# A change to a kernel

A Trainium2 kernel in raw Bass for eight cores. Each change is traced through the code before it is run; then its result is given, and at the end why.

## The inputs

From the reference program:

~~~python
D_MODEL = 1024
BATCH = 8
SEQ = 4096
DEPTH = 1
DA_HEADS = 4
DA_HEAD_DIM = 64
DA_V_DIM = 2 * DA_HEAD_DIM
DA_WIDTH = DA_HEADS * DA_V_DIM
QK_WIDTH = DA_HEADS * 2 * DA_HEAD_DIM
FT_GROUPS = 4
FT_GROUP_DIM = 128
FT_WIDTH = FT_GROUPS * FT_GROUP_DIM
MIX_WIDTH = DA_WIDTH + FT_WIDTH
IN_PROJ_WIDTH = 2 * QK_WIDTH + DA_WIDTH + FT_WIDTH
D_FF = 2816
CONV_WIDTH = 3
Q_BLOCK = 128
EPS = 1e-6
SUBLN_EPS = 1e-5
def setup_inputs(seed: int = 0) -> dict:
    key = jax.random.key(seed)
    ks = jax.random.split(key, 16)
    f32 = jnp.float32
    nrm = lambda k, shape, s: (jax.random.normal(k, shape, f32) * s)
    return {
        "x": jax.random.normal(ks[0], (BATCH, SEQ, D_MODEL), f32),
        "g_mix": 1.0 + nrm(ks[1], (DEPTH, D_MODEL), 0.02),
        "w_in": nrm(ks[2], (DEPTH, D_MODEL, IN_PROJ_WIDTH), D_MODEL ** -0.5),
        "lambda_q1": nrm(ks[3], (DEPTH, DA_HEAD_DIM), 0.1),
        "lambda_k1": nrm(ks[4], (DEPTH, DA_HEAD_DIM), 0.1),
        "lambda_q2": nrm(ks[5], (DEPTH, DA_HEAD_DIM), 0.1),
        "lambda_k2": nrm(ks[6], (DEPTH, DA_HEAD_DIM), 0.1),
        "g_subln": 1.0 + nrm(ks[7], (DEPTH, DA_V_DIM), 0.02),
        "w_ft": nrm(ks[8], (DEPTH, FT_GROUPS, FT_GROUP_DIM, FT_GROUP_DIM), FT_GROUP_DIM ** -0.5),
        "w_out": nrm(ks[9], (DEPTH, MIX_WIDTH, D_MODEL), MIX_WIDTH ** -0.5),
        "g_ffn": 1.0 + nrm(ks[10], (DEPTH, D_MODEL), 0.02),
        "w_up": nrm(ks[11], (DEPTH, D_MODEL, 2 * D_FF), D_MODEL ** -0.5),
        "w_conv": nrm(ks[12], (DEPTH, CONV_WIDTH, 2 * D_FF), CONV_WIDTH ** -0.5),
        "b_conv": nrm(ks[13], (DEPTH, 2 * D_FF), 0.01),
        "w_down": nrm(ks[14], (DEPTH, D_FF, D_MODEL), D_FF ** -0.5),
        "g_final": 1.0 + nrm(ks[15], (D_MODEL,), 0.02),
    }
~~~

## The kernel

This version passes the check below. Parts that the changes do not touch are left out, as marked.

~~~python
import math
from contextlib import ExitStack
import numpy as np
import concourse.bass as bass
import concourse.mybir as mybir
from concourse.bass_utils import run_bass_kernel_spmd
F32 = mybir.dt.float32
BF16 = mybir.dt.bfloat16
F16 = mybir.dt.float16
I32 = mybir.dt.int32
AF = mybir.ActivationFunctionType
ALU = mybir.AluOpType
AX = mybir.AxisListType
S_LEN = 4096
D = 1024
NT = S_LEN // 128
KC = D // 128
NH = 4
DFF = 2816
NCH = DFF // 128
EPS = 1e-6
SUBLN_EPS = 1e-5
LAMBDA_INIT = 0.8 - 0.6 * math.exp(0.0)
SLOPES = [2.0 ** (-8.0 * (h + 1) / NH) for h in range(NH)]
PI_IN = 3.1415925
FT_NORM = 1.0 / math.sqrt(4096.0 * 128.0)
def build_program():
    nc = bass.Bass("TRN2", target_bir_lowering=False, dynamic_dma_scratch_size=8192)
    def dr(n, shp, dt=F32, kind="ExternalInput"):
        return nc.dram_tensor(n, shp, dt, kind=kind).ap()
# ... lines 31 to 44 left out
    wup_s = nc.dram_tensor("wup_s", [NCH, 128, 2 * KC * 128], BF16).ap()
    y_s = nc.dram_tensor("y_s", [64, 128, 512], BF16).ap()
    with ExitStack() as st:
        def sb(name, shape, dt, stack=st):
            return stack.enter_context(nc.sbuf_tensor(name, shape, dt))
        def sem(name):
            return st.enter_context(nc.semaphore(name))
        mixT = sb("mixT", [128, 8, S_LEN], BF16)
        ident = sb("ident", [128, 128], BF16)
        gsub = sb("gsub", [128, 128], F32)
        wcv = sb("wcv", [128, 4, 2 * NCH], F32)
        lams = sb("lams", [128, 8], F32)
        nbias = sb("nbias", [128, 1], F32)
        pt = st.enter_context(nc.psum_tensor("pt", [128, 1024], BF16))
        pa = st.enter_context(nc.psum_tensor("pa", [128, 1024], F32))
        pb = st.enter_context(nc.psum_tensor("pb", [128, 1024], F32))
        pc = st.enter_context(nc.psum_tensor("pc", [128, 1536], F32))
        win_sb = mixT[:, 0:4, :].rearrange("p a (b n) -> p (a b) n", n=2048)
        s_iota0, s_const, s_lam, s_lame = sem("w_iota"), sem("w_const"), sem("w_lam"), sem("w_lame")
        s_wupc, s_wcv = sem("w_upcast"), sem("w_conv")
        N_CONST = 5 * 16
        with ExitStack() as phab:
            QT = sb("QT", [128, NH, S_LEN], BF16, phab)
            KT = sb("KT", [128, NH, S_LEN], BF16, phab)
            VA = sb("VA", [128, NT, NH, 129], BF16, phab)
            with ExitStack() as ph:
                NX = 3
                xt = [sb("xt%d" % i, [128, D], F32, ph) for i in range(NX)]
                xn = [sb("xn%d" % i, [128, D], BF16, ph) for i in range(2)]
                junk = sb("junkA", [128, D], BF16, ph)
                ssq = sb("ssqA", [128, 4], F32, ph)
                gmix = sb("gmix", [128, D], F32, ph)
                iota_i = sb("iota_i", [128, 128], I32, ph)
                lamt = sb("lamt", [128, 4, 64], F32, ph)
                hT = [sb("hT%d" % i, [128, KC, 512], BF16, ph) for i in range(2)]
                s_x = [sem("a_x%d" % i) for i in range(NX)]
                s_win = [sem("a_win%d" % i) for i in range(4)]
# ... lines 82 to 86 left out
                NSP = NT // 4
                def on_scalar(oi):
                    return oi < 8 and oi % 2 == 0
                def evicted(n):
                    sp, oi = divmod(n, 12)
                    if on_scalar(oi):
                        return s_evA, 4 * sp + oi // 2 + 1
                    return s_evD, 8 * sp + (oi // 2 + 1 if oi < 8 else oi - 8 + 5)
                def a_sync(e):
                    def load_x(t):
                        if t >= NX:
                            e.wait_ge(s_xn, t - NX + 1)
                        e.dma_start(out=xt[t % NX][:], in_=x_d[t * 128:(t + 1) * 128, :]).then_inc(s_x[t % NX], 16)
# ... lines 100 to 102 left out
                    load_x(2)
                    e.dma_start(out=gsub[:], in_=gsub_d.partition_broadcast(128)).then_inc(s_const, 16)
                    for i, ld in enumerate((lq1_d, lk1_d, lq2_d, lk2_d)):
                        e.dma_start(out=lamt[:, i, :], in_=ld.partition_broadcast(128)).then_inc(s_const, 16)
                    for t in range(3, NT):
                        load_x(t)
                def a_pool(e):
                    e.iota(iota_i[:], pattern=[[1, 128]], base=0, channel_multiplier=-1).then_inc(s_iota0, 1)
                    wsrc = win_d.rearrange("(k p) n -> p k n", p=128)
                    for q, c0 in ((2, 1024), (0, 0), (1, 512), (3, 1536)):
                        e.dma_start(out=win_sb[:, :, c0:c0 + 512], in_=wsrc[:, :, c0:c0 + 512]).then_inc(s_win[q], 16)
                    e.memset(VA[:, :, :, 128:129], 1.0)
                    usrc = wup_d.rearrange("(k p) (a i c) -> k a p i c", p=128, a=2, c=128)
                    udst = wup_s.rearrange("i p (a k c) -> k a p i c", a=2, k=KC)
                    e.wait_ge(s_xn, 4)
                    for kc in range(KC):
                        for a in range(2):
                            e.dma_start(out=udst[kc, a], in_=usrc[kc, a]).then_inc(s_wupc, 16)
                def a_tensor(e):
                    e.wait_ge(s_ident, 1)
                    for sp in range(NSP + 1):
                        for tt in range(4):
                            t = sp * 4 + tt
                            if sp < NSP:
# ... lines 127 to 129 left out
                                for kc in range(KC):
                                    ins = e.transpose(pt[:, kc * 128:(kc + 1) * 128], xn[t % 2][:, kc * 128:(kc + 1) * 128], ident[:])
                                ins.then_inc(s_tr, 1)
                            if sp > 0:
                                hs = (sp - 1) % 2
                                for oi in range(tt * 3, tt * 3 + 3):
# ... lines 136 to 138 left out
                                    if oi == 0:
                                        e.wait_ge(s_hT, 4 * sp)
                                    if sp == 1 and oi % 4 == 0:
                                        e.wait_ge(s_win[(0, 1, 3)[oi // 4]], 16)
                                    if n >= 3:
                                        e.wait_ge(*evicted(n - 3))
                                    for kc in range(KC):
                                        ins = e.matmul(pc[:, bank * 512:(bank + 1) * 512], lhsT=win_sb[:, kc, col0:col0 + 128], rhs=hT[hs][:, kc, :], start=(kc == 0), stop=(kc == KC - 1))
                                    ins.then_inc(s_proj, 1)
                            if sp < NSP:
                                pv = pa if t % 2 == 0 else pb
# ... lines 150 to 154 left out
                                for kc in range(KC):
                                    ins = e.matmul(pv[:, 0:512], lhsT=hT[sp % 2][:, kc, tt * 128:(tt + 1) * 128], rhs=win_sb[:, kc, 1024:1536], start=(kc == 0), stop=(kc == KC - 1))
                                ins.then_inc(s_v, 1)
                def a_scalar(e):
                    def statistics(t):
                        c = t % 4
                        e.wait_ge(s_x[t % NX], 16 * (t // NX + 1))
                        if t >= 4:
                            e.wait_ge(s_xn, t - 3)
                        e.activation(out=junk[:], in_=xt[t % NX][:], func=AF.Square, accum_out=ssq[:, c:c + 1]).then_inc(s_sq, 1)
                        e.wait_ge(s_var, t + 1)
                        e.activation(out=ssq[:, c:c + 1], in_=ssq[:, c:c + 1], func=AF.Ln).then_inc(s_ln, 1)
                        e.wait_ge(s_ln, t + 1)
                        e.activation(out=ssq[:, c:c + 1], in_=ssq[:, c:c + 1], func=AF.Exp, scale=-0.5).then_inc(s_rstd, 1)
                    statistics(0)
                    for sp in range(NSP + 1):
                        for tt in range(4):
                            t = sp * 4 + tt
                            if t + 1 < NT:
                                statistics(t + 1)
                            if sp < NSP:
                                e.wait_ge(s_tr, t + 1)
                                if tt == 0 and sp >= 2:
                                    e.wait_ge(s_proj, 12 * (sp - 1))
                                e.activation(out=hT[sp % 2][:, :, tt * 128:(tt + 1) * 128], in_=pt[:].rearrange("p (k n) -> p k n", k=KC), func=AF.Copy).then_inc(s_hT, 1)
                            if sp > 0:
                                for oi in range(tt * 3, tt * 3 + 3):
                                    n = (sp - 1) * 12 + oi
                                    if on_scalar(oi):
                                        e.wait_ge(s_proj, n + 1)
                                        dst = (QT, KT)[oi // 4]
                                        e.activation(out=dst[:, oi % 4, (sp - 1) * 512:sp * 512], in_=pc[:, n % 3 * 512:(n % 3 + 1) * 512], func=AF.Copy).then_inc(s_evA, 1)
                    e.wait_ge(s_lam, 4)
                    e.activation(out=lams[:, 2:4], in_=lams[:, 0:2], func=AF.Exp).then_inc(s_lame, 1)
                def a_vector(e):
                    def scaled(t):
                        c = t % 4
                        e.wait_ge(s_sq, t + 1)
                        e.tensor_scalar(out=ssq[:, c:c + 1], in0=ssq[:, c:c + 1], scalar1=1.0 / D, scalar2=EPS, op0=ALU.mult, op1=ALU.add).then_inc(s_var, 1)
                        e.wait_ge(s_rstd, t + 1)
                        if t >= 2:
                            e.wait_ge(s_tr, t - 1)
                        e.scalar_tensor_tensor(out=xn[t % 2][:], in0=xt[t % NX][:], scalar=ssq[:, c:c + 1], in1=gmix[:], op0=ALU.mult, op1=ALU.mult).then_inc(s_xn, 1)
                    e.memset(nbias[:], -PI_IN)
                    e.wait_ge(s_iota0, 1)
                    e.tensor_single_scalar(out=ident[:], in_=iota_i[:], scalar=0, op=ALU.is_equal).then_inc(s_ident, 1)
                    e.wait_ge(s_gm, 16)
                    scaled(0)
                    for sp in range(NSP + 1):
                        for tt in range(4):
                            t = sp * 4 + tt
                            if t + 1 < NT:
                                scaled(t + 1)
                            if sp > 0:
                                for oi in range(tt * 3, tt * 3 + 3):
                                    n = (sp - 1) * 12 + oi
                                    if not on_scalar(oi):
                                        e.wait_ge(s_proj, n + 1)
                                        src = pc[:, n % 3 * 512:(n % 3 + 1) * 512]
                                        cols = slice((sp - 1) * 512, sp * 512)
                                        dst = QT[:, oi % 4, cols] if oi < 4 else KT[:, oi % 4, cols] if oi < 8 else mixT[:, 4 + oi % 4, cols]
                                        e.tensor_copy(out=dst, in_=src).then_inc(s_evD, 1)
                            if sp < NSP:
                                e.wait_ge(s_v, t + 1)
                                pv = pa if t % 2 == 0 else pb
                                e.tensor_copy(out=VA[:, t, :, 0:128], in_=pv[:, 0:512].rearrange("p (h v) -> p h v", h=NH)).then_inc(s_vev, 1)
                    e.wait_ge(s_const, N_CONST)
                    e.tensor_scalar(out=gsub[:], in0=gsub[:], scalar1=1.0 - LAMBDA_INIT, scalar2=None, op0=ALU.mult)
                    e.tensor_tensor(out=lamt[:, 0, :], in0=lamt[:, 0, :], in1=lamt[:, 1, :], op=ALU.mult).then_inc(s_lam, 1)
                    e.tensor_tensor(out=lamt[:, 2, :], in0=lamt[:, 2, :], in1=lamt[:, 3, :], op=ALU.mult).then_inc(s_lam, 1)
                    e.wait_ge(s_lam, 1)
                    e.reduce_sum(out=lams[:, 0:1], in_=lamt[:, 0, :], axis=AX.X).then_inc(s_lam, 1)
                    e.wait_ge(s_lam, 2)
                    e.reduce_sum(out=lams[:, 1:2], in_=lamt[:, 2, :], axis=AX.X).then_inc(s_lam, 1)
                    e.wait_ge(s_lame, 1)
                    e.scalar_tensor_tensor(out=lams[:, 4:5], in0=lams[:, 3:4], scalar=-LAMBDA_INIT, in1=lams[:, 2:3], op0=ALU.add, op1=ALU.subtract)
                with nc.Block(no_gpsimd_drain=True) as block:
                    block.sync(a_sync)
                    block.gpsimd(a_pool)
                    block.tensor(a_tensor)
                    block.scalar(a_scalar)
                    block.vector(a_vector)
            with ExitStack() as ph:
                Rcol = sb("Rcol", [128, 60], I32, ph)
                colb = sb("colb", [128, NH, 60], F32, ph)
                R2 = sb("R2", [128, 4], I32, ph)
                R2f = sb("R2f", [128, 4], F32, ph)
                fpm = sb("fpm", [128, NH, 2, 4], F32, ph)
                Qr = sb("Qr", [128, 512], F32, ph)
                Qi = sb("Qi", [128, 512], I32, ph)
                Ti = sb("Ti", [128, 512], I32, ph)
                Tf = sb("Tf", [128, 512], F32, ph)
                Bt = sb("Bt", [128, 4, 512], F16, ph)
                ident16 = sb("ident16", [128, 128], F16, ph)
                Eb = sb("Eb", [128, 3, 2, 512], BF16, ph)
                Oul = sb("Oul", [128, 2, 3, 387], F32, ph)
                num = sb("num", [128, 8, 129], F32, ph)
                rden = sb("rden", [128, 8], F32, ph)
                Pn = sb("Pn", [128, 8, 128], F32, ph)
                o_t = sb("o_t", [128, 4, 128], F32, ph)
                junkB = sb("junkB", [128, 4, 128], F32, ph)
                ssb = sb("ssb", [128, 4], F32, ph)
                on_t = sb("on_t", [128, 4, 128], BF16, ph)
                s_iota, s_tabD, s_fpm = sem("b_iota"), sem("b_tabD"), sem("b_fpm")
                s_Ti, s_Tf, s_Bt = sem("b_Ti"), sem("b_Tf"), sem("b_Bt")
                s_qk, s_exp, s_av, s_avb = sem("b_qk"), sem("b_exp"), sem("b_av"), sem("b_avb")
                s_oev, s_num, s_nrm = sem("b_oev"), sem("b_num"), sem("b_nrm")
                s_ot, s_ss, s_var, s_ln, s_rstd = sem("b_ot"), sem("b_ss"), sem("b_var"), sem("b_ln"), sem("b_rstd")
# ... lines 263 to 268 left out
                inr_steps_of = {h: [si for si, (_, h_, r, kt) in enumerate(steps) if h_ == h and 0 <= kt - 4 * r <= 3] for h in range(NH)}
                def group_of(n, r, kt):
                    return groups_before[n] + (1 if r > 0 and kt >= 4 * r else 0)
                def closes(r, kt):
                    return kt == 4 * r - 1 or kt == NT - 1
                def acc_ap(idx):
                    o0 = (idx // 3) * 512 + (idx % 3) * 129
                    return pc[:, o0:o0 + 129]
                def oul(t, idx):
                    return Oul[:, t, idx // 3, (idx % 3) * 129:(idx % 3) * 129 + 129]
                def b_sync(e):
                    e.dma_start(out=wcv[:, 0:3, :], in_=wconv_d.rearrange("t (c p) -> p t c", p=128), allow_slow_non_contiguous=True).then_inc(s_wcv, 16)
                    e.dma_start(out=wcv[:, 3, :], in_=bconv_d.rearrange("(c p) -> p c", p=128), allow_slow_non_contiguous=True).then_inc(s_wcv, 16)
                def b_pool(e):
                    e.iota(Rcol[:], pattern=[[128, 60]], base=-28 * 128 - 256, channel_multiplier=1)
                    e.iota(R2[:], pattern=[[128, 4]], base=-256, channel_multiplier=1)
                    e.iota(Qi[:], pattern=[[1, 512]], base=-256, channel_multiplier=0).then_inc(s_iota, 1)
                    for h in range(NH):
                        for a in range(4):
                            if h * 4 + a >= 1:
                                e.wait_ge(s_Tf, 4 * (h * 4 + a - 1) + 1)
                            e.iota(Ti[:], pattern=[[-1, 512]], base=128 * a, channel_multiplier=1).then_inc(s_Ti, 1)
                def b_tensor(e):
                    def qk(si):
                        n, h, r, kt = steps[si]
                        a = kt - 4 * r
                        inr = 0 <= a <= 3
                        ps = pa if si % 2 == 0 else pb
                        if si >= 2:
                            e.wait_ge(s_exp, si - 1)
                        for c in range(2):
                            ins = e.matmul(ps[:, c * 512:(c + 1) * 512], lhsT=KT[c * 64:(c + 1) * 64, h, kt * 128:(kt + 1) * 128], rhs=QT[c * 64:(c + 1) * 64, h, r * 512:(r + 1) * 512], start=True, stop=not inr)
                        if inr:
                            e.wait_ge(s_Bt, 4 * (h + 1))
                            for c in range(2):
                                ins = e.matmul(ps[:, c * 512:(c + 1) * 512], lhsT=ident16[:], rhs=Bt[:, a, :], start=False, stop=True)
                        ins.then_inc(s_qk, 1)
                    def av(si):
                        n, h, r, kt = steps[si]
                        g = group_of(n, r, kt)
                        opens = kt == 0 or kt == 4 * r
                        e.wait_ge(s_exp, si + 1)
                        for c in range(2):
                            for j in range(4):
                                idx = c * 4 + j
                                if opens and idx % 3 == 0 and g >= 1:
                                    e.wait_ge(s_oev, 3 * (g - 1) + idx // 3 + 1)
                                ins = e.matmul(acc_ap(idx), lhsT=Eb[:, si % 3, c, j * 128:(j + 1) * 128], rhs=VA[:, kt, h, :], start=(opens and idx % 3 == 0), stop=(closes(r, kt) and idx in (2, 5, 7)))
                                if closes(r, kt) and idx in (2, 5):
                                    ins.then_inc(s_avb, 1)
                        ins.then_inc(s_av, 1)
                    def turn(m):
                        e.wait_ge(s_on, 4 * (m + 1))
                        if m >= 1:
                            e.wait_ge(s_mix, m)
                        for j in range(4):
                            ins = e.transpose(pt[:, j * 128:(j + 1) * 128], on_t[:, j, :], ident[:])
                        ins.then_inc(s_tr, 1)
                    qk(0)
                    qk(1)
                    for si, (n, h, r, kt) in enumerate(steps):
                        if si + 2 < len(steps):
                            qk(si + 2)
                        av(si)
                        if kt == 26 and n >= 1:
                            turn(n - 1)
                    turn(len(blocks) - 1)
                def b_scalar(e):
                    e.wait_ge(s_tabD, 3)
                    for h in range(NH):
                        for q in range(2):
                            ins = e.activation(out=fpm[:, h, q, :], in_=R2f[:], func=AF.Exp, scale=SLOPES[h] * (1 if q == 0 else -1))
                    ins.then_inc(s_fpm, 1)
                    e.wait_ge(s_tabD, 3 + 3 * NH)
                    def rstd(m):
                        e.wait_ge(s_var, m + 1)
                        e.activation(out=ssb[:], in_=ssb[:], func=AF.Ln).then_inc(s_ln, 1)
                        e.wait_ge(s_ln, m + 1)
                        e.activation(out=ssb[:], in_=ssb[:], func=AF.Exp, scale=-0.5).then_inc(s_rstd, 1)
                    for si, (n, h, r, kt) in enumerate(steps):
                        a = kt - 4 * r
                        ps = pa if si % 2 == 0 else pb
                        e.wait_ge(s_qk, si + 1)
                        if si >= 3:
                            e.wait_ge(s_av, si - 2)
                        e.activation(out=Eb[:, si % 3, :, :].rearrange("p c n -> p (c n)"), in_=ps[:, 0:1024], func=AF.Exp, bias=colb[:, h, a + 28:a + 29], scale=0.125).then_inc(s_exp, 1)
                        if kt == 22 and n >= 1:
                            rstd(n - 1)
                    rstd(len(blocks) - 1)
                def b_vector(e):
                    e.wait_ge(s_iota, 1)
                    e.tensor_copy(out=Qr[:], in_=Qi[:]).then_inc(s_tabD, 1)
                    e.tensor_copy(out=R2f[:], in_=R2[:]).then_inc(s_tabD, 1)
                    e.tensor_copy(out=ident16[:], in_=ident[:]).then_inc(s_tabD, 1)
                    for h in range(NH):
                        e.tensor_scalar(out=colb[:, h, 0:28], in0=Rcol[:, 0:28], scalar1=SLOPES[h], scalar2=None, op0=ALU.mult).then_inc(s_tabD, 1)
                        e.tensor_scalar(out=colb[:, h, 32:60], in0=Rcol[:, 32:60], scalar1=-SLOPES[h], scalar2=None, op0=ALU.mult).then_inc(s_tabD, 1)
                        e.memset(colb[:, h, 28:32], 0.0).then_inc(s_tabD, 1)
                    e.wait_ge(s_tabD, 1)
                    def bias_tables(h):
                        for a in range(4):
                            k = h * 4 + a
                            e.wait_ge(s_Ti, k + 1)
                            if k >= 1:
                                e.wait_ge(s_Bt, k)
                            e.tensor_copy(out=Tf[:], in_=Ti[:]).then_inc(s_Tf, 1)
                            e.wait_ge(s_Tf, 4 * k + 1)
                            e.scalar_tensor_tensor(out=Tf[:], in0=Tf[:], scalar=-1.0, in1=Tf[:], op0=ALU.mult, op1=ALU.max).then_inc(s_Tf, 1)
                            e.wait_ge(s_Tf, 4 * k + 2)
                            e.tensor_tensor(out=Tf[:], in0=Tf[:], in1=Qr[:], op=ALU.add).then_inc(s_Tf, 1)
                            e.wait_ge(s_Tf, 4 * k + 3)
                            e.tensor_scalar(out=Tf[:], in0=Tf[:], scalar1=-8.0 * SLOPES[h], scalar2=None, op0=ALU.mult).then_inc(s_Tf, 1)
                            e.wait_ge(s_Tf, 4 * k + 4)
                            if h >= 1:
                                e.wait_ge(s_qk, inr_steps_of[h - 1][-1] + 1)
                            e.tensor_copy(out=Bt[:, a, :], in_=Tf[:]).then_inc(s_Bt, 1)
                    num_before = [0]
                    for _, r in blocks:
                        num_before.append(num_before[-1] + (16 if r > 0 else 8))
                    def combine(m):
                        h, r = blocks[m]
                        for idx in range(8):
                            e.tensor_scalar(out=num[:, idx, :], in0=oul(0, idx), scalar1=fpm[:, h, 0, idx % 4:idx % 4 + 1], scalar2=None, op0=ALU.mult).then_inc(s_num, 1)
                        if r > 0:
                            for idx in range(8):
                                e.wait_ge(s_num, num_before[m] + idx + 1)
                                e.scalar_tensor_tensor(out=num[:, idx, :], in0=oul(1, idx), scalar=fpm[:, h, 1, idx % 4:idx % 4 + 1], in1=num[:, idx, :], op0=ALU.mult, op1=ALU.add).then_inc(s_num, 1)
                        e.wait_ge(s_num, num_before[m + 1])
                        e.reciprocal(out=rden[:], in_=num[:, :, 128]).then_inc(s_nrm, 1)
                        e.wait_ge(s_nrm, 9 * m + 1)
                        for idx in range(8):
                            e.tensor_scalar(out=Pn[:, idx, :], in0=num[:, idx, 0:128], scalar1=rden[:, idx:idx + 1], scalar2=None, op0=ALU.mult).then_inc(s_nrm, 1)
                        e.wait_ge(s_nrm, 9 * (m + 1))
                        e.scalar_tensor_tensor(out=o_t[:], in0=Pn[:, 4:8, :], scalar=lams[:, 4:5], in1=Pn[:, 0:4, :], op0=ALU.mult, op1=ALU.add).then_inc(s_ot, 1)
                        e.wait_ge(s_ot, m + 1)
                        for j in range(4):
                            e.scalar_tensor_tensor(out=junkB[:, j, :], in0=o_t[:, j, :], scalar=1.0, in1=o_t[:, j, :], op0=ALU.mult, op1=ALU.mult, accum_out=ssb[:, j:j + 1]).then_inc(s_ss, 1)
                        e.wait_ge(s_ss, 4 * (m + 1))
                        e.tensor_scalar(out=ssb[:], in0=ssb[:], scalar1=1.0 / 128, scalar2=SUBLN_EPS, op0=ALU.mult, op1=ALU.add).then_inc(s_var, 1)
                    def normalize(m):
                        h, r = blocks[m]
                        e.wait_ge(s_rstd, m + 1)
                        if m >= 1:
                            e.wait_ge(s_tr, m)
                        for j in range(4):
                            e.scalar_tensor_tensor(out=on_t[:, j, :], in0=o_t[:, j, :], scalar=ssb[:, j:j + 1], in1=gsub[:], op0=ALU.mult, op1=ALU.mult).then_inc(s_on, 1)
                        e.wait_ge(s_tr, m + 1)
                        e.tensor_copy(out=mixT[:, h, r * 512:(r + 1) * 512], in_=pt[:, 0:512]).then_inc(s_mix, 1)
                    bias_tables(0)
                    e.wait_ge(s_fpm, 1)
                    for si, (n, h, r, kt) in enumerate(steps):
                        if si + 2 < len(steps) and h + 1 < NH and si + 2 == inr_steps_of[h][-1]:
                            bias_tables(h + 1)
                        if closes(r, kt):
                            g = group_of(n, r, kt)
                            t = 0 if kt == NT - 1 else 1
                            if g >= 1 and kt != NT - 1 and n >= 1:
                                e.wait_ge(s_num, num_before[n])
                            for bk in range(3):
                                w_ = 387 if bk < 2 else 258
                                if bk < 2:
                                    e.wait_ge(s_avb, 2 * g + bk + 1)
                                else:
                                    e.wait_ge(s_av, si + 1)
                                e.tensor_copy(out=Oul[:, t, bk, 0:w_], in_=pc[:, bk * 512:bk * 512 + w_]).then_inc(s_oev, 1)
                            if kt == NT - 1:
                                e.wait_ge(s_oev, 3 * (g + 1))
                        if n >= 1 and kt == 1:
                            combine(n - 1)
                        elif n >= 1 and kt == 26:
                            normalize(n - 1)
                    combine(len(blocks) - 1)
                    normalize(len(blocks) - 1)
                with nc.Block(no_gpsimd_drain=True) as block:
                    block.sync(b_sync)
                    block.gpsimd(b_pool)
                    block.tensor(b_tensor)
                    block.scalar(b_scalar)
                    block.vector(b_vector)
# ... lines 448 to 452 left out
        with ExitStack() as ph:
            NB1 = 64
            YC = 8
            wfs = sb("wfs", [128, 4, 128], F32, ph)
            WC = sb("WC", [128, 256], F32, ph)
            G = sb("G", [128, 4, 256], BF16, ph)
# ... lines 459 to 473 left out
            PH = [sb("PH%d" % i, [128, 16, 128], I32, ph) for i in range(2)]
            MB = sb("MB", [128, NB1, 128], BF16, ph)
# ... lines 476 to 487 left out
            NQ = 64 // YC
# ... lines 489 to 503 left out
            def d_pool(e):
                e.iota(ci[:], pattern=[[1, 128]], base=0, channel_multiplier=0)
                e.iota(part_i[:], pattern=[[0, 1]], base=0, channel_multiplier=1)
                e.iota(row_i[:], pattern=[[1, NB1]], base=0, channel_multiplier=64)
                e.iota(kp_i[:], pattern=[[0, 2], [1, 64]], base=0, channel_multiplier=0)
                e.iota(t2_i[:], pattern=[[1, 64]], base=0, channel_multiplier=0).then_inc(s_iota, 1)
                for c in range(4):
                    e.dma_start(out=Wout[:, 2 * c:2 * c + 2, :], in_=wout_d[c * 256:(c + 1) * 256, :].rearrange("(k p) n -> p k n", p=128)).then_inc(s_wo, 16)
# ... lines 512 to 520 left out
                def step_z(b):
                    ps = pa[:, (b % 2) * 512:(b % 2 + 1) * 512]
                    if b >= 2:
                        e.wait_ge(s_zev, b - 1)
                    for g in range(4):
                        for ri in range(2):
                            ins = e.matmul(ps[ri * 64:(ri + 1) * 64, g * 128:(g + 1) * 128], lhsT=mixT[:, 4 + g, b:S_LEN:64], rhs=G[:, g, ri * 128:(ri + 1) * 128], start=(g == 0), stop=(g == 3))
                    ins.then_inc(s_z, 1)
                def step_y(b):
                    ps = pb[:, (b % 2) * 512:(b % 2 + 1) * 512]
                    if b % 16 == 0:
                        e.wait_ge(s_MB, b // 16 + 1)
                    e.wait_ge(s_zev, b + 1)
                    if b >= 2:
                        e.wait_ge(s_yev, b - 1)
                    e.matmul(ps, lhsT=MB[:, b, :], rhs=Zb[b % 4][:], start=True, stop=True).then_inc(s_y, 1)
# ... lines 537 to 552 left out
            def out_cols(m):
                q, g = divmod(m, 4)
                return mixT[:, 4 + g, :].rearrange("p (kb kq) -> p kb kq", kq=64)[:, :, q * YC:(q + 1) * YC]
            def out_sums(m):
                return pc[:, (m % 3) * 512:(m % 3 + 1) * 512].rearrange("p (k n) -> p n k", k=YC)
# ... lines 558 to 625 left out
        with ExitStack() as ph:
            NX1 = 7
            NB = 8
            HU = 2 * NCH
# ... lines 630 to 644 left out
            HEAD = 5
            up_buf = (pc, pa, pb)
            def fronts_of(b):
                return list(range(4 * b + HEAD, min(4 * b + HEAD + 4, NT)))
            def banks(q):
                return up_buf[q % 3][:, 0:1024].rearrange("p (h n) -> p h n", h=2)
            def f_sync(e):
                def load_wup(n):
                    if n >= 3:
                        e.wait_ge(s_up, 2 * (n - 2))
                    e.dma_start(out=wup[n % 3][:].rearrange("p a k c -> p (a k c)"), in_=wup_s[n % NCH, :, :]).then_inc(s_wup[n % 3], 16)
                def load_x(T):
                    if T >= NX1:
                        e.wait_ge(s_y[T % NX1], 16 * (T // NX1))
                    e.dma_start(out=x1[:, T % NX1, :], in_=x_d[T * 128:(T + 1) * 128, :]).then_inc(s_x[T % NX1], 16)
                def store_y(g):
                    e.wait_ge(s_yn, g + 1)
                    e.dma_start(out=y_d[g * 128:(g + 1) * 128, :], in_=x1[:, g % NX1, :]).then_inc(s_y[g % NX1], 16)
# ... lines 663 to 700 left out
                def turn(T):
                    e.wait_ge(s_xn, T + 1)
                    if T >= 1:
                        e.wait_ge(s_h2T, T)
                    for kc in range(KC):
                        ins = e.transpose(pt[:, kc * 128:(kc + 1) * 128], xn2[T % 2][:, kc * 128:(kc + 1) * 128], ident[:])
                    ins.then_inc(s_tr, 1)
# ... lines 708 to 775 left out
                def transposed(T):
                    e.wait_ge(s_tr, T + 1)
                    e.activation(out=mixT[:, :, T * 128:(T + 1) * 128], in_=pt[:].rearrange("p (k m) -> p k m", k=KC), func=AF.Copy).then_inc(s_h2T, 1)
# ... lines 779 to 788 left out
                def silu(u):
                    e.wait_ge(s_cnv, 4 * u + 2)
                    e.activation(out=tgv[u % 3][:, 0, :, :], in_=tgv[u % 3][:, 0, :, :], func=AF.Silu).then_inc(s_silu, 1)
# ... lines 792 to 819 left out
                def residual(T):
                    pp = pa if T % 2 == 0 else pb
                    xs = x1[:, T % NX1, :]
                    e.wait_ge(s_x[T % NX1], 16 * (T // NX1 + 1))
                    e.wait_ge(s_outp, T + 1)
                    e.tensor_tensor(out=xs, in0=xs, in1=pp[:], op=ALU.add).then_inc(s_x1, 1)
                def normed(T):
                    xs = x1[:, T % NX1, :]
                    c = T % 8
                    e.wait_ge(s_sq, T + 1)
                    e.tensor_scalar(out=ssF[:, c:c + 1], in0=ssF[:, c:c + 1], scalar1=1.0 / D, scalar2=EPS, op0=ALU.mult, op1=ALU.add).then_inc(s_var, 1)
                    e.wait_ge(s_rstd, T + 1)
                    e.scalar_tensor_tensor(out=xn2[T % 2][:], in0=xs, scalar=ssF[:, c:c + 1], in1=gffn[:], op0=ALU.mult, op1=ALU.mult).then_inc(s_xn, 1)
# ... lines 833 to 883 left out
def kernel(**inputs):
    nc = build_program()
    x = np.asarray(inputs["x"], dtype=np.float32)
    B = x.shape[0]
# ... lines 888 to 901 left out
~~~

## The check

Each version is built for the chip and then run in the instruction-level simulator with its race detector on. The run must end, and the outputs must be finite and agree with the reference within bounds. A version can fail by a data race, a semaphore race, a deadlock, NaN or inf, wrong values, a read of memory that it has not written, or a refusal by the build. The simulator fills memory that was never written with NaN and refuses most reads of bytes that still belong to an earlier tile.

## Change 1, to the kernel above

~~~diff
--- before.py
+++ after.py
@@ -67,6 +67,25 @@
             QT = sb("QT", [128, NH, S_LEN], BF16, phab)
             KT = sb("KT", [128, NH, S_LEN], BF16, phab)
             VA = sb("VA", [128, NT, NH, 129], BF16, phab)
+            colb = sb("colb", [128, NH, 60], F32, phab)
+            R2f = sb("R2f", [128, 4], F32, phab)
+            fpm = sb("fpm", [128, NH, 2, 4], F32, phab)
+            D0 = sb("D0", [128, 512], F32, phab)
+            Qs = sb("Qs", [128, 512], F32, phab)
+            Tf = sb("Tf", [128, 512], F32, phab)
+            Bt = sb("Bt", [128, 4, 512], F16, phab)
+            ident16 = sb("ident16", [128, 128], F16, phab)
+            s_Qs, s_Tf, s_Bt = sem("b_Qs"), sem("b_Tf"), sem("b_Bt")
+            def bias_tile(e, h, a):
+                k = 4 * h + a
+                e.wait_ge(s_Qs, h + 1)
+                if k >= 1:
+                    e.wait_ge(s_Bt, k)
+                e.tensor_scalar(out=Tf[:], in0=D0[:], scalar1=128.0 * a, scalar2=None, op0=ALU.add).then_inc(s_Tf, 1)
+                e.wait_ge(s_Tf, 2 * k + 1)
+                e.scalar_tensor_tensor(out=Tf[:], in0=Tf[:], scalar=-1.0, in1=Tf[:], op0=ALU.mult, op1=ALU.max).then_inc(s_Tf, 1)
+                e.wait_ge(s_Tf, 2 * k + 2)
+                e.scalar_tensor_tensor(out=Bt[:, a, :], in0=Tf[:], scalar=-8.0 * SLOPES[h], in1=Qs[:], op0=ALU.mult, op1=ALU.add).then_inc(s_Bt, 1)
             with ExitStack() as ph:
                 NX = 3
                 xt = [sb("xt%d" % i, [128, D], F32, ph) for i in range(NX)]
@@ -75,6 +94,10 @@
                 ssq = sb("ssqA", [128, 4], F32, ph)
                 gmix = sb("gmix", [128, D], F32, ph)
                 iota_i = sb("iota_i", [128, 128], I32, ph)
+                Qi = sb("Qi", [128, 512], I32, ph)
+                Rcol = sb("Rcol", [128, 60], I32, ph)
+                R2 = sb("R2", [128, 4], I32, ph)
+                s_iotaB, s_pre, s_D0 = sem("a_iotaB"), sem("a_pre"), sem("a_D0")
                 lamt = sb("lamt", [128, 4, 64], F32, ph)
                 hT = [sb("hT%d" % i, [128, KC, 512], BF16, ph) for i in range(2)]
                 s_x = [sem("a_x%d" % i) for i in range(NX)]
@@ -112,6 +135,9 @@
                     for q, c0 in ((2, 1024), (0, 0), (1, 512), (3, 1536)):
                         e.dma_start(out=win_sb[:, :, c0:c0 + 512], in_=wsrc[:, :, c0:c0 + 512]).then_inc(s_win[q], 16)
                     e.memset(VA[:, :, :, 128:129], 1.0)
+                    e.iota(Rcol[:], pattern=[[128, 60]], base=-28 * 128 - 256, channel_multiplier=1)
+                    e.iota(R2[:], pattern=[[128, 4]], base=-256, channel_multiplier=1)
+                    e.iota(Qi[:], pattern=[[1, 512]], base=-256, channel_multiplier=0).then_inc(s_iotaB, 1)
                     usrc = wup_d.rearrange("(k p) (a i c) -> k a p i c", p=128, a=2, c=128)
                     udst = wup_s.rearrange("i p (a k c) -> k a p i c", a=2, k=KC)
                     e.wait_ge(s_xn, 4)
@@ -172,6 +198,14 @@
                             t = sp * 4 + tt
                             if t + 1 < NT:
                                 statistics(t + 1)
+                            if t == 20:
+                                e.wait_ge(s_lam, 4)
+                                e.activation(out=lams[:, 2:4], in_=lams[:, 0:2], func=AF.Exp).then_inc(s_lame, 1)
+                            if t == 21:
+                                e.wait_ge(s_pre, 1)
+                                for h in range(NH):
+                                    for q in range(2):
+                                        e.activation(out=fpm[:, h, q, :], in_=R2f[:], func=AF.Exp, scale=SLOPES[h] * (1 if q == 0 else -1))
                             if sp < NSP:
                                 e.wait_ge(s_tr, t + 1)
                                 if tt == 0 and sp >= 2:
@@ -184,8 +218,6 @@
                                         e.wait_ge(s_proj, n + 1)
                                         dst = (QT, KT)[oi // 4]
                                         e.activation(out=dst[:, oi % 4, (sp - 1) * 512:sp * 512], in_=pc[:, n % 3 * 512:(n % 3 + 1) * 512], func=AF.Copy).then_inc(s_evA, 1)
-                    e.wait_ge(s_lam, 4)
-                    e.activation(out=lams[:, 2:4], in_=lams[:, 0:2], func=AF.Exp).then_inc(s_lame, 1)
                 def a_vector(e):
                     def scaled(t):
                         c = t % 4
@@ -195,6 +227,35 @@
                         if t >= 2:
                             e.wait_ge(s_tr, t - 1)
                         e.scalar_tensor_tensor(out=xn[t % 2][:], in0=xt[t % NX][:], scalar=ssq[:, c:c + 1], in1=gmix[:], op0=ALU.mult, op1=ALU.mult).then_inc(s_xn, 1)
+                    def constants(part):
+                        if part == 0:
+                            e.wait_ge(s_iotaB, 1)
+                            e.tensor_copy(out=R2f[:], in_=R2[:]).then_inc(s_pre, 1)
+                            e.tensor_copy(out=ident16[:], in_=ident[:])
+                            e.tensor_scalar(out=Qs[:], in0=Qi[:], scalar1=-8.0 * SLOPES[0], scalar2=None, op0=ALU.mult).then_inc(s_Qs, 1)
+                        elif 1 <= part <= NH:
+                            h = part - 1
+                            e.tensor_scalar(out=colb[:, h, 0:28], in0=Rcol[:, 0:28], scalar1=SLOPES[h], scalar2=None, op0=ALU.mult)
+                            e.tensor_scalar(out=colb[:, h, 32:60], in0=Rcol[:, 32:60], scalar1=-SLOPES[h], scalar2=None, op0=ALU.mult)
+                            e.memset(colb[:, h, 28:32], 0.0)
+                        elif part == 5:
+                            e.wait_ge(s_pre, 1)
+                            e.tensor_scalar(out=D0[:], in0=Qi[:], scalar1=-1.0, scalar2=R2f[:, 0:1], op0=ALU.mult, op1=ALU.add).then_inc(s_D0, 1)
+                        elif 6 <= part <= 9:
+                            e.wait_ge(s_D0, 1)
+                            bias_tile(e, 0, part - 6)
+                        elif part == 10:
+                            e.wait_ge(s_const, N_CONST)
+                            e.tensor_scalar(out=gsub[:], in0=gsub[:], scalar1=1.0 - LAMBDA_INIT, scalar2=None, op0=ALU.mult)
+                            e.tensor_tensor(out=lamt[:, 0, :], in0=lamt[:, 0, :], in1=lamt[:, 1, :], op=ALU.mult).then_inc(s_lam, 1)
+                            e.tensor_tensor(out=lamt[:, 2, :], in0=lamt[:, 2, :], in1=lamt[:, 3, :], op=ALU.mult).then_inc(s_lam, 1)
+                        elif part == 11:
+                            e.wait_ge(s_lam, 2)
+                            e.reduce_sum(out=lams[:, 0:1], in_=lamt[:, 0, :], axis=AX.X).then_inc(s_lam, 1)
+                            e.reduce_sum(out=lams[:, 1:2], in_=lamt[:, 2, :], axis=AX.X).then_inc(s_lam, 1)
+                        elif part == 16:
+                            e.wait_ge(s_lame, 1)
+                            e.scalar_tensor_tensor(out=lams[:, 4:5], in0=lams[:, 3:4], scalar=-LAMBDA_INIT, in1=lams[:, 2:3], op0=ALU.add, op1=ALU.subtract)
                     e.memset(nbias[:], -PI_IN)
                     e.wait_ge(s_iota0, 1)
                     e.tensor_single_scalar(out=ident[:], in_=iota_i[:], scalar=0, op=ALU.is_equal).then_inc(s_ident, 1)
@@ -205,6 +266,7 @@
                             t = sp * 4 + tt
                             if t + 1 < NT:
                                 scaled(t + 1)
+                            constants(4 * sp + tt - 8)
                             if sp > 0:
                                 for oi in range(tt * 3, tt * 3 + 3):
                                     n = (sp - 1) * 12 + oi
@@ -218,16 +280,6 @@
                                 e.wait_ge(s_v, t + 1)
                                 pv = pa if t % 2 == 0 else pb
                                 e.tensor_copy(out=VA[:, t, :, 0:128], in_=pv[:, 0:512].rearrange("p (h v) -> p h v", h=NH)).then_inc(s_vev, 1)
-                    e.wait_ge(s_const, N_CONST)
-                    e.tensor_scalar(out=gsub[:], in0=gsub[:], scalar1=1.0 - LAMBDA_INIT, scalar2=None, op0=ALU.mult)
-                    e.tensor_tensor(out=lamt[:, 0, :], in0=lamt[:, 0, :], in1=lamt[:, 1, :], op=ALU.mult).then_inc(s_lam, 1)
-                    e.tensor_tensor(out=lamt[:, 2, :], in0=lamt[:, 2, :], in1=lamt[:, 3, :], op=ALU.mult).then_inc(s_lam, 1)
-                    e.wait_ge(s_lam, 1)
-                    e.reduce_sum(out=lams[:, 0:1], in_=lamt[:, 0, :], axis=AX.X).then_inc(s_lam, 1)
-                    e.wait_ge(s_lam, 2)
-                    e.reduce_sum(out=lams[:, 1:2], in_=lamt[:, 2, :], axis=AX.X).then_inc(s_lam, 1)
-                    e.wait_ge(s_lame, 1)
-                    e.scalar_tensor_tensor(out=lams[:, 4:5], in0=lams[:, 3:4], scalar=-LAMBDA_INIT, in1=lams[:, 2:3], op0=ALU.add, op1=ALU.subtract)
                 with nc.Block(no_gpsimd_drain=True) as block:
                     block.sync(a_sync)
                     block.gpsimd(a_pool)
@@ -235,19 +287,8 @@
                     block.scalar(a_scalar)
                     block.vector(a_vector)
             with ExitStack() as ph:
-                Rcol = sb("Rcol", [128, 60], I32, ph)
-                colb = sb("colb", [128, NH, 60], F32, ph)
-                R2 = sb("R2", [128, 4], I32, ph)
-                R2f = sb("R2f", [128, 4], F32, ph)
-                fpm = sb("fpm", [128, NH, 2, 4], F32, ph)
-                Qr = sb("Qr", [128, 512], F32, ph)
-                Qi = sb("Qi", [128, 512], I32, ph)
-                Ti = sb("Ti", [128, 512], I32, ph)
-                Tf = sb("Tf", [128, 512], F32, ph)
-                Bt = sb("Bt", [128, 4, 512], F16, ph)
-                ident16 = sb("ident16", [128, 128], F16, ph)
                 Eb = sb("Eb", [128, 3, 2, 512], BF16, ph)
-                Oul = sb("Oul", [128, 2, 3, 387], F32, ph)
+                Oul = sb("Oul", [128, 3, 3, 387], F32, ph)
                 num = sb("num", [128, 8, 129], F32, ph)
                 rden = sb("rden", [128, 8], F32, ph)
                 Pn = sb("Pn", [128, 8, 128], F32, ph)
@@ -255,8 +296,6 @@
                 junkB = sb("junkB", [128, 4, 128], F32, ph)
                 ssb = sb("ssb", [128, 4], F32, ph)
                 on_t = sb("on_t", [128, 4, 128], BF16, ph)
-                s_iota, s_tabD, s_fpm = sem("b_iota"), sem("b_tabD"), sem("b_fpm")
-                s_Ti, s_Tf, s_Bt = sem("b_Ti"), sem("b_Tf"), sem("b_Bt")
                 s_qk, s_exp, s_av, s_avb = sem("b_qk"), sem("b_exp"), sem("b_av"), sem("b_avb")
                 s_oev, s_num, s_nrm = sem("b_oev"), sem("b_num"), sem("b_nrm")
                 s_ot, s_ss, s_var, s_ln, s_rstd = sem("b_ot"), sem("b_ss"), sem("b_var"), sem("b_ln"), sem("b_rstd")
@@ -279,15 +318,6 @@
                 def b_sync(e):
                     e.dma_start(out=wcv[:, 0:3, :], in_=wconv_d.rearrange("t (c p) -> p t c", p=128), allow_slow_non_contiguous=True).then_inc(s_wcv, 16)
                     e.dma_start(out=wcv[:, 3, :], in_=bconv_d.rearrange("(c p) -> p c", p=128), allow_slow_non_contiguous=True).then_inc(s_wcv, 16)
-                def b_pool(e):
-                    e.iota(Rcol[:], pattern=[[128, 60]], base=-28 * 128 - 256, channel_multiplier=1)
-                    e.iota(R2[:], pattern=[[128, 4]], base=-256, channel_multiplier=1)
-                    e.iota(Qi[:], pattern=[[1, 512]], base=-256, channel_multiplier=0).then_inc(s_iota, 1)
-                    for h in range(NH):
-                        for a in range(4):
-                            if h * 4 + a >= 1:
-                                e.wait_ge(s_Tf, 4 * (h * 4 + a - 1) + 1)
-                            e.iota(Ti[:], pattern=[[-1, 512]], base=128 * a, channel_multiplier=1).then_inc(s_Ti, 1)
                 def b_tensor(e):
                     def qk(si):
                         n, h, r, kt = steps[si]
@@ -330,16 +360,10 @@
                         if si + 2 < len(steps):
                             qk(si + 2)
                         av(si)
-                        if kt == 26 and n >= 1:
+                        if kt == (27 if r == 7 else 28) and n >= 1:
                             turn(n - 1)
                     turn(len(blocks) - 1)
                 def b_scalar(e):
-                    e.wait_ge(s_tabD, 3)
-                    for h in range(NH):
-                        for q in range(2):
-                            ins = e.activation(out=fpm[:, h, q, :], in_=R2f[:], func=AF.Exp, scale=SLOPES[h] * (1 if q == 0 else -1))
-                    ins.then_inc(s_fpm, 1)
-                    e.wait_ge(s_tabD, 3 + 3 * NH)
                     def rstd(m):
                         e.wait_ge(s_var, m + 1)
                         e.activation(out=ssb[:], in_=ssb[:], func=AF.Ln).then_inc(s_ln, 1)
@@ -352,36 +376,16 @@
                         if si >= 3:
                             e.wait_ge(s_av, si - 2)
                         e.activation(out=Eb[:, si % 3, :, :].rearrange("p c n -> p (c n)"), in_=ps[:, 0:1024], func=AF.Exp, bias=colb[:, h, a + 28:a + 29], scale=0.125).then_inc(s_exp, 1)
-                        if kt == 22 and n >= 1:
+                        if kt == (25 if r == 3 else 22) and n >= 1:
                             rstd(n - 1)
                     rstd(len(blocks) - 1)
                 def b_vector(e):
-                    e.wait_ge(s_iota, 1)
-                    e.tensor_copy(out=Qr[:], in_=Qi[:]).then_inc(s_tabD, 1)
-                    e.tensor_copy(out=R2f[:], in_=R2[:]).then_inc(s_tabD, 1)
-                    e.tensor_copy(out=ident16[:], in_=ident[:]).then_inc(s_tabD, 1)
-                    for h in range(NH):
-                        e.tensor_scalar(out=colb[:, h, 0:28], in0=Rcol[:, 0:28], scalar1=SLOPES[h], scalar2=None, op0=ALU.mult).then_inc(s_tabD, 1)
-                        e.tensor_scalar(out=colb[:, h, 32:60], in0=Rcol[:, 32:60], scalar1=-SLOPES[h], scalar2=None, op0=ALU.mult).then_inc(s_tabD, 1)
-                        e.memset(colb[:, h, 28:32], 0.0).then_inc(s_tabD, 1)
-                    e.wait_ge(s_tabD, 1)
                     def bias_tables(h):
+                        e.wait_ge(s_qk, inr_steps_of[h - 1][-1] + 1)
+                        e.wait_ge(s_Bt, 4 * h)
+                        e.tensor_scalar(out=Qs[:], in0=Qs[:], scalar1=SLOPES[h] / SLOPES[h - 1], scalar2=None, op0=ALU.mult).then_inc(s_Qs, 1)
                         for a in range(4):
-                            k = h * 4 + a
-                            e.wait_ge(s_Ti, k + 1)
-                            if k >= 1:
-                                e.wait_ge(s_Bt, k)
-                            e.tensor_copy(out=Tf[:], in_=Ti[:]).then_inc(s_Tf, 1)
-                            e.wait_ge(s_Tf, 4 * k + 1)
-                            e.scalar_tensor_tensor(out=Tf[:], in0=Tf[:], scalar=-1.0, in1=Tf[:], op0=ALU.mult, op1=ALU.max).then_inc(s_Tf, 1)
-                            e.wait_ge(s_Tf, 4 * k + 2)
-                            e.tensor_tensor(out=Tf[:], in0=Tf[:], in1=Qr[:], op=ALU.add).then_inc(s_Tf, 1)
-                            e.wait_ge(s_Tf, 4 * k + 3)
-                            e.tensor_scalar(out=Tf[:], in0=Tf[:], scalar1=-8.0 * SLOPES[h], scalar2=None, op0=ALU.mult).then_inc(s_Tf, 1)
-                            e.wait_ge(s_Tf, 4 * k + 4)
-                            if h >= 1:
-                                e.wait_ge(s_qk, inr_steps_of[h - 1][-1] + 1)
-                            e.tensor_copy(out=Bt[:, a, :], in_=Tf[:]).then_inc(s_Bt, 1)
+                            bias_tile(e, h, a)
                     num_before = [0]
                     for _, r in blocks:
                         num_before.append(num_before[-1] + (16 if r > 0 else 8))
@@ -392,7 +396,7 @@
                         if r > 0:
                             for idx in range(8):
                                 e.wait_ge(s_num, num_before[m] + idx + 1)
-                                e.scalar_tensor_tensor(out=num[:, idx, :], in0=oul(1, idx), scalar=fpm[:, h, 1, idx % 4:idx % 4 + 1], in1=num[:, idx, :], op0=ALU.mult, op1=ALU.add).then_inc(s_num, 1)
+                                e.scalar_tensor_tensor(out=num[:, idx, :], in0=oul(1 + m % 2, idx), scalar=fpm[:, h, 1, idx % 4:idx % 4 + 1], in1=num[:, idx, :], op0=ALU.mult, op1=ALU.add).then_inc(s_num, 1)
                         e.wait_ge(s_num, num_before[m + 1])
                         e.reciprocal(out=rden[:], in_=num[:, :, 128]).then_inc(s_nrm, 1)
                         e.wait_ge(s_nrm, 9 * m + 1)
@@ -414,16 +418,17 @@
                             e.scalar_tensor_tensor(out=on_t[:, j, :], in0=o_t[:, j, :], scalar=ssb[:, j:j + 1], in1=gsub[:], op0=ALU.mult, op1=ALU.mult).then_inc(s_on, 1)
                         e.wait_ge(s_tr, m + 1)
                         e.tensor_copy(out=mixT[:, h, r * 512:(r + 1) * 512], in_=pt[:, 0:512]).then_inc(s_mix, 1)
-                    bias_tables(0)
-                    e.wait_ge(s_fpm, 1)
                     for si, (n, h, r, kt) in enumerate(steps):
-                        if si + 2 < len(steps) and h + 1 < NH and si + 2 == inr_steps_of[h][-1]:
-                            bias_tables(h + 1)
                         if closes(r, kt):
                             g = group_of(n, r, kt)
-                            t = 0 if kt == NT - 1 else 1
-                            if g >= 1 and kt != NT - 1 and n >= 1:
-                                e.wait_ge(s_num, num_before[n])
+                            if kt == NT - 1:
+                                t = 0
+                                if n >= 1:
+                                    e.wait_ge(s_num, num_before[n])
+                            else:
+                                t = 1 + n % 2
+                                if n >= 2:
+                                    e.wait_ge(s_num, num_before[n - 1])
                             for bk in range(3):
                                 w_ = 387 if bk < 2 else 258
                                 if bk < 2:
@@ -431,17 +436,18 @@
                                 else:
                                     e.wait_ge(s_av, si + 1)
                                 e.tensor_copy(out=Oul[:, t, bk, 0:w_], in_=pc[:, bk * 512:bk * 512 + w_]).then_inc(s_oev, 1)
-                            if kt == NT - 1:
-                                e.wait_ge(s_oev, 3 * (g + 1))
-                        if n >= 1 and kt == 1:
+                        if n >= 1 and kt == (4 * r - 1 if r in (1, 2) else 12 if r == 3 else 1):
+                            e.wait_ge(s_oev, 3 * groups_before[n])
                             combine(n - 1)
-                        elif n >= 1 and kt == 26:
+                        if n >= 1 and kt == (28 if r == 3 else 26):
                             normalize(n - 1)
+                        if kt == 14 and n in (8, 15, 24):
+                            bias_tables({8: 1, 15: 2, 24: 3}[n])
+                    e.wait_ge(s_oev, 3 * groups_before[len(blocks)])
                     combine(len(blocks) - 1)
                     normalize(len(blocks) - 1)
                 with nc.Block(no_gpsimd_drain=True) as block:
                     block.sync(b_sync)
-                    block.gpsimd(b_pool)
                     block.tensor(b_tensor)
                     block.scalar(b_scalar)
                     block.vector(b_vector)
~~~

### Trace

1. The hunks, in order.
 - Longer-lived scope `phab`: gains colb, R2f, fpm, D0, Qs, Tf, Bt, ident16, three semaphores and `bias_tile`.
 - Phase A scope: gains Qi, Rcol, R2 and s_iotaB, s_pre, s_D0.
 - a_pool: three iotas after the VA memset.
 - a_scalar: the lambda Exp moves to t=20, and eight fpm activations come at t=21.
 - a_vector: `constants(4*sp+tt-8)` replaces the tail.
 - Phase B scope: the old tables leave, and Oul grows from 2 to 3 slots.
 - b_pool and four semaphores go.
 - b_tensor: `turn` at kt 27 or 28. b_scalar: rstd at kt 25 or 22, preamble gone.
 - b_vector: new bias_tables, Oul slot choice, and moved combine, normalize and table positions.

2. Does phase A still fit? Bytes per partition:
 - Whole-program tiles: 65536+256+512+704+32+4 = 67044.
 - QT, KT, VA: 32768+32768+33024 = 98560.
 - New in phab: 960+16+128+2048+2048+2048+4096+256 = 11600.
 - Old phase A: 12288+4096+2048+16+4096+512+1024+16384 = 40464.
 - New phase A: 2048+240+16 = 2304.
 - Sum: 219972.

 Active size is 229376. With `dynamic_dma_scratch_size=8192` taken off, about 221,200 remain, so about 1,200 bytes are spare. Rounding the few small tiles to 32 bytes costs under 100. If the carveout stayed at the Trainium skill's usual 16 KiB (SBUF), the limit would be about 208 KiB and this would not fit; the explicit 8192 argument speaks for the larger limit. Lines 82 to 86 are left out; a tile there is not visible. Phase B is 67044+98560+11600+28824+4644 = 210672, smaller. It fits, with a small reserve of doubt.

3. Are the Pool results complete when read? Order is memset VA, Rcol, R2, then Qi with `.then_inc(s_iotaB, 1)`. Vector waits s_iotaB at t=8 (part 0). Each Q7 core takes its own partitions in order, and the increment needs all eight cores, so Rcol and R2 have landed too. The iotas sit before `e.wait_ge(s_xn, 4)`, so Vector cannot be waiting on something Pool withholds. The VA memset precedes this same increment, so removing b_pool's later increment does not leave it unordered.

4. Same-engine reads on Vector.
 - ident16 reads ident without its own wait. Vector's earlier `e.wait_ge(s_tr, t - 1)` comes from Tensor after `e.wait_ge(s_ident, 1)`, so the write is complete.
 - D0 reads R2f behind `e.wait_ge(s_pre, 1)`. Its operands are int32 in0, an fp32 immediate and an fp32 [128,1] scalar; the stream and the scalar are each converted to fp32.
 - Parts 6 to 9 (t=14..17) wait s_D0 1 and s_Qs 1.

5. The arithmetic and counts of `bias_tile`. D0 = -(q-256)+(p-256) = p-q. The old Ti was p-q+128a, and the new Tf adds 128a. Bt = -8·slope·|T| + Qs with Qs = -8·slope·(q-256), equal to the old product. For later heads Qs is multiplied by a ratio of powers of two, which is exact.

 For k=0, s_Tf goes 1, 2 and s_Bt 1. For k=5, the first Tf write waits s_Bt 5 and the following waits are 11 and 12. For k=15, they are 31 and 32. Every RAW and WAR on Tf has a wait.

6. Lambda. Part 10 (t=18) waits s_const 80, the five printed DMAs, and raises s_lam to 2. Part 11 (t=19) waits 2, which covers both products, and raises it to 4. Scalar at t=20 first runs statistics(21), which needs scaled(21) in Vector's t=20 trip, after part 11. Then s_lam 4 holds. Vector waits s_lame only at t=24. Could this be circular? Vector's t=20 to 23 work needs Scalar trips that follow only the t=20 wait, already met. No cycle.

7. fpm and colb have no increments of their own. Scalar waits s_pre (Vector, t=8) before fpm. Vector first reads fpm in combine(0), after s_av, which depends on s_exp from later Scalar work. colb is finished by t=12; Scalar then waits s_var values of later Vector instructions throughout phase A. Both engines are strict FIFO, and the block boundary lies between as well.

8. When are the tables of head h rebuilt? The block order is in left-out lines 263 to 268. Calls come at kt=14 of n = 8, 15, 24. With r rising for heads 0 and 2 and falling for 1 and 3, n=8 is r=7, n=15 is r=0 and n=24 is r=7.
 - n=8: head 0's last in-range step is past, and head 1 first needs s_Bt 8 at kt=28.
 - n=15: head 1's last in-range step is kt=3; head 2's first qk is issued at Tensor's kt=30.
 - n=24: need at kt=28.

 A plain r=0..7 order would hang at n=8, since Tensor would need the table before Vector reaches kt=14. The printed lines do not establish the order, but these three numbers, and the special case r==7, suit only the alternating one.

9. Oul reuse. Slot 0 is written at kt=31 after `e.wait_ge(s_num, num_before[n])`, so combine(n-1) has read it. Slot 1+n%2 was last used by n-2 at the latest; `num_before[n - 1]` means combine(n-2) is over. combine(m) reads `oul(1 + m % 2, idx)`, the slot its block wrote. Trip n=1, r=1: the close at kt=3 fills slot 2, then the s_oev wait is 3·groups_before[1] = 3, then combine(0) runs. For n=2, r=2, the close at kt=7 fills slot 1 after s_num 8. The final index groups_before[32] needs a list one longer than blocks; its construction is left out.

10. Is there a cycle in the moved turns? For r=7, Vector normalizes at kt=26 and waits s_tr from turn at Tensor's kt=27, which stands before av(28). That av waits s_oev of the group closed at 27, copied after normalize. It resolves. At r=6 the close at 23 precedes normalize at 26 and turn at 28. At r=3, combine is at 12, rstd at Scalar's 25, normalize and turn at 28, with no close between. At r=1 and 2, combine at 3 and 7 precedes rstd at 22. After the loop, rstd(31), normalize(31) up to its s_on increments, turn(31) and normalize(31)'s final copy meet in that dependency order. on_t, ssb and o_t keep their s_tr, s_on and s_rstd chain.

11. Removed names. s_iota, s_tabD, s_fpm and s_Ti vanish with all their printed phase B waits; four semaphores go and four net new ones come, so the number is unchanged. Phase D's s_iota must be defined in its own left-out lines, as its waits count from one.

12. Weighing. No fault follows from the printed lines. The riskiest new access is the Bt rewrite for head 1 while head 0's matmuls might still read it, closed by `e.wait_ge(s_qk, inr_steps_of[h - 1][-1] + 1)`. Remaining doubts are the block order, the length of groups_before and the 1.2 KB of space. The forecast is a pass.

Verdict before the run: it passes the check (chance of passing: 84 in 100).

### Result

The version passed the check. It also gave the right result on a Trainium2 chip.

## Why change 1 passed

A near version deadlocked:

~~~text
DeadlockException: Deadlock detected!
simulate(): machine quiescent with 5 timeline(s) still parked — deadlock:
  Core 0: PE waits for DVE, DVE waits for PE.
  Core 0: PE is stuck at I-5660 (EventSemaphore, just before kernel.py:346): b_oev (Sem137) is 39 and must be >= 40. DVE I-19145 (TensorCopy, kernel.py:438) would add 1, but comes 4 instructions after I-19141, where DVE is stuck; 140 more instructions would add to it.
  Core 0: DVE is stuck at I-19141 (EventSemaphore, just before kernel.py:420): b_tr (Sem146) is 6 and must be >= 7. PE I-5676 (Matmult, kernel.py:355) would add 1, but comes 16 instructions after I-5660, where PE is stuck; 25 more instructions would add to it.
[cut]
~~~

From that version to this one:

~~~diff
--- before.py
+++ after.py
@@ -361,5 +361,5 @@
                             qk(si + 2)
                         av(si)
-                        if kt == 28 and n >= 1:
+                        if kt == (27 if r == 7 else 28) and n >= 1:
                             turn(n - 1)
                     turn(len(blocks) - 1)
~~~

The weakest place is the first `r == 7` block. There Vector runs `normalize(n - 1)` at kt 26, and it ends in `e.wait_ge(s_tr, m + 1)`. Only afterwards does Vector copy the group that closes at kt 27 (`kt == 4 * r - 1`). Tensor's `av` at kt 28 opens the next group and waits `s_oev` for that copy. So `turn`, which raises `s_tr`, must be issued before that `av`: `if kt == (27 if r == 7 else 28) and n >= 1:` puts it after av(27).

The near version had `kt == 28` for every r, so `turn` followed av(28). Its message matches n = 7: 13 groups precede that block, 39 copies are done, and group 14 needs `3 * (g - 1) + 1` = 40. `b_tr` is 6, and normalize(6) needs 7. Counted from the code, the copy is 4 instructions after Vector's wait and the last transpose 16 after Tensor's, as reported. Each engine waits for an instruction behind the other's wait.

For other r no group closes between normalize and turn. The deciding rule, that an engine's waits block what it issues later, shows in the code and the message. The simulator pass and the correct chip run agree.

The trace in hindsight. The forecast was right. Step 10 decided it: for r=7 it put turn at kt 27 "before av(28)" and the copy of the group closed at 27 after normalize, the very order whose loss deadlocked the near version. Step 12 instead named the `Bt` rewrite as the riskiest access; its wait does close it.

One claim goes too far: step 8's "suit only the alternating one". The three numbers also fit a rising head 0 followed by three falling heads, and every order of the blocks has `r == 7` blocks that need the special case. The byte sums of step 2, the counts of steps 5, 6 and 9, and step 11's semaphore count recompute as written.

Step 2's larger limit and possible hidden tiles, step 8's block order, step 9's `groups_before` length and step 11's phase D `s_iota` rested on left-out lines or inference. The pass settles that the build fits and completes; the message's 39, 40 and 6, 7 fit a rising first head. Step 8's hang under a plain order is not run.

To carry over. When a change moves a cross-engine handshake within a pipelined loop, check for each special trip that the instruction raising the semaphore is issued before any wait on work the other engine has queued behind its own wait.
